# A change to a kernel

A Trainium2 kernel in raw Bass. Each change is traced through the code before it is run; then its result is given, and at the end why.

## The inputs

From the reference program:

~~~python
D_MODEL = 1024
BATCH = 1
SEQ = 256
DEPTH = 1
D_MIX = D_MODEL
D_CONV = D_MIX // 2
D_RET = D_MIX - D_CONV
N_RET_HEADS = 4
RET_HEAD_DIM = D_RET // N_RET_HEADS
CONV_WIDTH = 31
CHUNK = 128
D_FF = ((8 * D_MODEL // 3 + 255) // 256) * 256
D_PLE = 256
ROPE_BASE = 10000.0
EPS = 1e-6
D_IN = 2 * D_CONV + 4 * D_RET
GRID_W = 64
MEM_LEN = 256
HG_HEADS = 8
HG_DIM = 128
HG_WIDTH = HG_HEADS * HG_DIM
HG_CHUNK = 64
NA_HEADS = 8
NA_DIM = 64
NA_WIDTH = NA_HEADS * NA_DIM
NA_KH = 8
NA_KW = 16
CA_HEADS = 4
CA_DIM = 128
CA_WIDTH = CA_HEADS * CA_DIM
N_BRANCH = 3
D_FF_2 = 2816
CONV_W = 3
F_FLOOR = 1e-12
MASK_NEG = -1e30
IN_SIZES = (HG_WIDTH,) * 5 + (NA_WIDTH,) * 3 + (CA_WIDTH,) + (D_MODEL,) * N_BRANCH
IN_COLS = sum(IN_SIZES)
_drawn_inputs = setup_inputs
def setup_inputs(seed=0):
    out = dict(first_inputs(seed))
    for name, value in second_inputs(seed + 1).items():
        if name != "x":
            out[name + "_2"] = value
    return out
def setup_inputs(seed=0):
    import zlib
    import numpy as np
    out = dict(_drawn_inputs(seed))
    spreads = {}
    factors = {'mix_pre_norm': 4.206,
     'conv_dw_b': 4.367,
     'conv_ln_w': 7.924,
     'conv_ln_b': 8.0,
     'mix_post_norm': 7.139,
     'ffn_pre_norm': 7.204,
     'ffn_post_norm': 8.0,
     'ple_post_norm': 27.666,
     'norm_mix_2': 8.0,
     'hg_gnorm_2': 8.0,
     'na_rpb_2': 33.574,
     'mem_norm_2': 21.428,
     'norm_ffn_2': 19.438,
     'conv_b_2': 39.753,
     'norm_final_2': 21.562}
    for name, (base, spread) in spreads.items():
        noise = np.random.default_rng([zlib.crc32(name.encode()), seed]).standard_normal(out[name].shape)
        drawn = base * np.exp(spread * noise) if base else spread * noise
        out[name] = __import__('jax').numpy.asarray(drawn.astype(out[name].dtype))
    for name, factor in factors.items():
        out[name] = (out[name] * factor).astype(out[name].dtype)
    return out
~~~

## The kernel

This version passes the check below. Parts that the changes do not touch are left out, as marked.

~~~python
from contextlib import ExitStack
import numpy as np
import concourse.bass as bass
from concourse import mybir
P = 128
D = 1024
S = 256
KT = D // P
DC = 512
DFF = 2816
FT = DFF // P
CW = 31
SHARED = 16
EPS = 1e-6
# ... lines 15 to 19 left out
UNITS = 4
UB = 8
# ... lines 22 to 62 left out
        before = [m for m in RING if m < n and b in filled_banks(m) + read_banks(m)]
# ... lines 64 to 93 left out
STAT = {name: n for n, (name, _) in enumerate(STATS)}
ROOTS = [name for name, _ in STATS if name != "ln_mean"]
SQ_BEFORE = {name: sum(c for _, c in STATS[:n]) for n, (name, _) in enumerate(STATS)}
# ... lines 97 to 102 left out
GAINS = ("mix_pre", "mem", "mix_post", "ffn_pre", "ffn_post", "ple_post", "mix2", "ffn2", "final")
TOKEN_NORMS = [("mix_pre", 0), ("mix_pre", 1), ("mem", 0), ("mem", 1),
               ("mix_post", 0), ("ffn_pre", 0), ("mix_post", 1), ("ffn_pre", 1), ("ffn_post", 0), ("ffn_post", 1),
               ("ple_post", 0), ("ple_post", 1), ("mix2", 0), ("mix2", 1),
               ("ffn2", 0), ("ffn2", 1), ("final", 0), ("final", 1)]
NORM = {key: n for n, key in enumerate(TOKEN_NORMS)}
# ... lines 109 to 114 stand in the diff
def lo_count(u, who):
    return sum(1 for e in LO_ENGINE[:u + 1] if e == who)
def ahead_target(n):
    return min(NUNITS, FIRST_BLOCK[n] // UB + UNITS)
def split_target(n):
    return min(NUNITS, (FIRST_BLOCK[n + 1] - 1) // UB + UNITS)
def behind_target(n):
    return min(NUNITS, FIRST_BLOCK[n + 1] // UB + UNITS)
def freed_count(n, who):
    return sum(1 for f in FILLS[:n + 1] if f[3] == who)
def program(nc, x_tok, mem_tok, pt, wstream, wproj, vecs, gains, consts, rope_tab, decay_tab, rpb, out, toep):
    ctx = ExitStack()
    with ctx:
        def sb(name, shape):
            return ctx.enter_context(nc.sbuf_tensor(name, [P] + shape, F32))
        def sem(name):
            return ctx.enter_context(nc.semaphore(name))
# ... lines 132 to 134 left out
        def place(name, shape, dt=F32, offset=None):
            size = int(np.prod(shape)) * 4
            if offset is None:
                offset = top[0]
                top[0] += (size + 31) // 32 * 32
            assert offset + size <= base + 4 * SBUF_WORDS, (name, offset + size - base)
            return nc.alloc_sbuf_tensor_at(name, [P] + shape, dt, offset=offset)
        w_hi = place("w_hi", [UNITS, UB, P], R32)
        w_lo = place("w_lo", [UNITS, UB, P], R32)
        h_both = place("h", [KT, 2, S], R32)
        h = h_both[:].rearrange("p k b s -> p b k s")
        arena = (top[0] + 127) // 128 * 128
        top[0] = arena + 1024 * ARENA_KIB
        raw = place("raw", [RAW, 16, P])
        x = place("x", [2, D])
        y = place("y", [KT, S])
        sq = place("sq", [KT, S])
# ... lines 152 to 157 stand in the diff
        spare = place("spare", [16])
        gate_tmp = place("gate_tmp", [2, 2, S])
        prod_tmp = place("prod_tmp", [2, S])
        mem_k = place("mem_k", [CA, S])
        mem_v = place("mem_v", [2, DC])
        lb = place("lb", [6, 16])
        soft = place("soft", [2, 3, 2])
# ... lines 165 to 170 stand in the diff
        k_raw = at(13, "k_raw", RET, S)
        v_ret = at(17, "v_ret", 2, DC)
        g_ret = at(21, "g_ret", RET, S)
        o_ret = at(25, "o_ret", RET, S)
        s_ret = at(29, "s_ret", RET, 384)
# ... lines 176 to 181 left out
        diag = at(67, "diag", CW, P)
        mem = at(25, "mem", 2, D)
        mix = at(35, "mix", 2, KT, S, dt=R32)
        ff = at(0, "ff", 2, FT, S, dt=R32)
        w_ple = at(9, "w_ple", 2, D)
# ... lines 187 to 193 stand in the diff
        k_fb = at(16, "k_fb", 2, HG, S)
        q_bf = at(32, "q_bf", 2, HG, S)
        k_f, k_b, q_b, q_f = k_fb[:, 0], k_fb[:, 1], q_bf[:, 0], q_bf[:, 1]
        v_hg = at(48, "v_hg", 2, D)
        st_hg = at(56, "st_hg", HG, 4 * P)
# ... lines 199 to 216 left out
        y_tok = y[:].rearrange("p a s -> p (a s)").rearrange("p (t d) -> p t d", t=2)
        q_tok = sq[:].rearrange("p a s -> p (a s)").rearrange("p (t d) -> p t d", t=2)
# ... lines 219 to 222 left out
        acc = ctx.enter_context(nc.psum_tensor("acc", [P, 2, D], F32))
        acc4 = acc[:].rearrange("p t (b a s) -> p (t b) a s", b=2, a=2)
        sc = [acc[:, i // 2, 512 * (i % 2):512 * (i % 2) + 512] for i in range(4)]
        mix_keys = sem("mix_keys")
        load_x = [sem(f"load_x{i}") for i in range(2)]
# ... lines 228 to 230 left out
        load_gain = {name: sem("load_gain_" + name) for name in GAINS}
# ... lines 232 to 248 left out
        mean_ready = sem("mean_ready")
        dev_ready = sem("dev_ready")
        e_ready = sem("e_ready")
        t_full = sem("t_full")
# ... lines 253 to 261 left out
        gate_done = sem("gate_done")
        sq_ready = sem("sq_ready")
        stat_done = sem("stat_done")
        root_done = sem("root_done")
# ... lines 266 to 271 stand in the diff
        diag_conv = sem("diag_conv")
        diag_out = sem("diag_out")
        rope_ready = sem("rope_ready")
        sc_done = sem("sc_done")
# ... lines 276 to 310 left out
        out_ready = sem("out_ready")
# ... lines 312 to 326 left out
        def wait_summed(eng, name, j):
            eng.wait_ge(summed, WIDE_FILLS.index((name, j)) + 1)
        def flat(b):
            return b[:].rearrange("p a s -> p (a s)")
        def first_unit(name):
            return FIRST_BLOCK[fi(name)] // UB
        def end_unit(name):
            return FIRST_BLOCK[fi(name) + 1] // UB
        def wait_sum(eng, name, tt):
            if tt == 0:
                eng.wait_ge(acc_done, SUMS.index(name) + 1)
# ... lines 338 to 344 stand in the diff
        def gate_slot(name, j):
            return (freed_count(fi(name, j), "dve") - 1) % 2
        def wait_gate_slot(eng, name, j):
            d = freed_count(fi(name, j), "dve") - 1
# ... lines 349 to 366 left out
        def unit_of_raw(u):
            return raw[:, (u // 2) % RAW, UB * (u % 2):UB * (u % 2) + UB]
        def as_f32(v):
            return v.bitcast(F32)
        def partners(first, b):
            n = first.shape[-1] * (first.shape[1] if len(first.shape) == 3 else 1)
            return bass.AP(tensor=first.tensor, offset=first.offset,
                           ap=[first.ap[0], [2 * b, n // (2 * b)], [HG * S + b, 2], [1, b]])
        block = ctx.enter_context(nc.Block())
        @block.sync
        def _(sp):
# ... lines 378 to 387 stand in the diff
                        c = lo_count(2 * (n - RAW) + 1, who)
                        if c:
                            sp.wait_ge(lo_ready[who], c)
                if n == FIRST_BLOCK[fi("mhg", 1)] // 16:
                    sp.wait_ge(toep_row, 16)
                    sp.wait_ge(level_ready, 1 + len(LEVELS))
                    for half in range(2):
                        for hd in range(NA):
                            off = (hd * 15 + 5 - half) * P
                            src = bass.AP(tensor=toep.tensor, offset=toep.offset + off, ap=[[1, 64], [P, 6], [1, 64]])
                            sp.dma_start(toep_t[64 * half:64 * half + 64, hd].rearrange("p (d c) -> p d c", c=64),
                                         src).then_inc(toep_load, 16)
                sp.dma_start(raw[:, n % RAW], wstream[n]).then_inc(slot_ready[n % RAW], 16)
                if n == 0:
                    sp.dma_start(vec[:], vecs).then_inc(load_params, 16)
                    sp.dma_start(con[:, P:3 * P], consts[:, P:3 * P]).then_inc(load_params, 16)
                if n == 1:
                    sp.dma_start(mem[:], mem_tok).then_inc(load_mem, 16)
                    load_row("mem")
                if n == 6:
                    sp.dma_start(rope[:], rope_tab).then_inc(load_side, 16)
                    sp.dma_start(decay[:], decay_tab).then_inc(load_side, 16)
                    sp.dma_start(con[:, 3 * P:], consts[:, 3 * P:]).then_inc(load_side, 16)
                if n == FIRST_BLOCK[fi("wout")] // 16 + 2:
                    sp.wait_ge(sc_done, SC_RO + RET)
                    sp.dma_start(p_in[:], pt).then_inc(load_ple, 16)
                    sp.dma_start(w_ple[:], wproj).then_inc(load_ple, 16)
                if n == FIRST_BLOCK[fi("wout")] // 16 + 3:
                    sp.wait_ge(diag_conv, 5)
                    load_row("mix_post")
                    load_row("ffn_pre")
                if n == FIRST_BLOCK[fi("ff", 4)] // 16:
                    sp.wait_ge(pe_step, fill_step(fi("ff", 0)))
# ... lines 421 to 423 left out
                if n == FIRST_BLOCK[fi("wout2")] // 16:
                    sp.wait_ge(pe_step, fill_step(fi("mca", 3)))
                    load_row("ffn2")
                if n == FIRST_BLOCK[fi("up", 4)] // 16:
                    sp.wait_ge(pe_step, fill_step(fi("up", 0)))
                    load_row("final")
            for p in range(4):
                tt, half = divmod(p, 2)
                sp.wait_ge(out_ready, p + 1)
                sp.dma_start(out[:, tt, 512 * half:512 * half + 512], y_tok[:, tt, 512 * half:512 * half + 512]
                             ).then_inc(stored, 16)
            sp.wait_ge(stored, 64)
        @block.gpsimd
        def _(pool):
            chain = [0]
            def link(ins):
                chain[0] += 1
                ins.then_inc(pool_chain, 1)
                return chain[0]
# ... lines 443 to 450 left out
            def feed(target):
                for u in range(fed[0], target):
                    if LO_ENGINE[u] == "pool":
                        pool.wait_ge(hi_ready, u + 1)
                        nc.gpsimd.tensor_tensor(w_lo[:, u % UNITS], unit_of_raw(u), as_f32(w_hi[:, u % UNITS]),
                                                ALU.subtract).then_inc(lo_ready["pool"], 1)
                fed[0] = max(fed[0], target)
            feed(ahead_target(fi("mhg", 1)))
            pool.wait_ge(toep_load, 16 * 2 * NA)
            for half in range(2):
# ... lines 461 to 470 left out
                pool.wait_ge(toep_sel, half + 1)
            feed(NUNITS)
        @block.scalar
        def _(act):
            A = nc.scalar.activation
            chain = [0]
            fed = [0]
            def feed(target):
                for u in range(fed[0], target):
                    if u % 2 == 0:
                        act.wait_ge(slot_ready[(u // 2) % RAW], 16 * (u // 2 // RAW + 1))
                    if u >= UNITS:
                        act.wait_ge(pe_step, unit_step(u - UNITS))
                    nc.scalar.copy(w_hi[:, u % UNITS], unit_of_raw(u)).then_inc(hi_ready, 1)
                fed[0] = max(fed[0], target)
            def mean_square(name, tt, src, spare_out):
                n = NORM[name, tt]
                A(spare_out, src, ACT.Square, scale=1.0 / 32.0, accum_out=sums[:, 0, n:n + 1]).then_inc(mean_ready, 1)
            def deviation(name, tt):
                n = NORM[name, tt]
                act.wait_ge(mean_ready, n + 1)
                A(sums[:, 1, n:n + 1], sums[:, 0, n:n + 1], ACT.Sqrt, bias=eps[:, 0:1]).then_inc(dev_ready, 1)
            def sum_squares(stage, name, tt):
                wait_sum(act, stage, tt)
                mean_square(name, tt, acc[:, tt], q_tok[:, tt])
                deviation(name, tt)
            def x_squares(stage, name, tt):
# ... lines 498 to 503 stand in the diff
            def feed_next(stage, count):
                feed(end_unit(stage) + count)
            def root(name, n=S):
                act.wait_ge(stat_done, STAT[name] + 1)
                if STAT[name]:
                    act.wait_ge(stat_read, STAT[name])
                A(std[:, 0:n], st[:, 0:n], ACT.Sqrt, bias=eps[:, 0:1]).then_inc(root_done, 1)
            def prime(func):
                prime.count += 1
                A(spare[:, prime.count:prime.count + 1], spare[:, 0:1], func)
            prime.count = 0
            def level_keys(i):
                b = LEVELS[i]
                act.wait_ge(level_ready, i + 1)
                for half in range(2):
                    dst = k_mix[half].rearrange("p a s -> p (a s)").rearrange("p (n two b) -> p n two b", two=2, b=b)
                    nc.scalar.copy(dst, partners(k_f[:, 4 * half:4 * half + 4], b)).then_inc(mix_keys, 1)
# ... lines 521 to 529 left out
            def copy_fill(name, j, dst, func=None, view=None):
                wait_fill(name, j)
                src = bank(name, j)[:]
                if func is None:
                    nc.scalar.copy(dst, src).then_inc(freed["act"], 1)
                else:
                    A(dst, src, func).then_inc(freed["act"], 1)
            act.wait_ge(eps_ready, 2)
            prime(ACT.Sqrt)
            for tt in range(2):
                act.wait_ge(load_x[tt], 16)
# ... lines 541 to 553 left out
            def build_diag(group, t):
                for w in range(8 * group, min(8 * group + 8, CW)):
                    A(diag[:, w], mat("ident"), ACT.Identity, scale=col("dw_w", 4 * w + t)).then_inc(diag_ready, 1)
            for j in range(4):
                wait_fill("conv", j)
                wait_gate_slot(act, "conv", j)
                A(gate_tmp[:, gate_slot("conv", j), 0], bank("conv", j)[:, 1], ACT.Sigmoid).then_inc(gate_done, 1)
                build_diag(j, 2)
            act.wait_ge(lb_exp, 1)
            A(lb[:, 1], lb[:, 0], ACT.Exp).then_inc(lb_exp, 1)
# ... lines 564 to 567 left out
            for g in range(4):
                act.wait_ge(diag_conv, g + 1)
                if g == 3:
                    A(conv_y[:, 2], sc[3][:, 0:S], ACT.Identity, bias=col("dw_b", 2)).then_inc(diag_out, 1)
# ... lines 572 to 580 left out
            for hd in range(RET):
                act.wait_ge(sc_done, SC_RO + hd + 1)
                A(sq[:, 4 + hd], sc[hd][:, 0:S], ACT.Square).then_inc(ret_squares, 1)
                nc.scalar.copy(o_ret[:, hd], sc[hd][:, 0:S]).then_inc(o_copied, 1)
            for hd in range(RET):
                act.wait_ge(ret_stat, hd + 1)
                A(ret_inv[:, hd], sc[hd][:, 0:S], ACT.Sqrt, bias=eps[:, 0:1]).then_inc(ret_root, 1)
            act.wait_ge(conv_ready, 2)
            A(sq[:, 0:4], conv_y[:], ACT.Square).then_inc(sq_ready, 1)
# ... lines 590 to 596 left out
            for j in range(4):
                A(conv_y[:, j], conv_y[:, j], ACT.Silu, bias=col("ln_b", j), scale=col("ln_w", j)).then_inc(mix_full, 1)
# ... lines 599 to 624 left out
            for j in range(23):
                if j < 22:
# ... lines 627 to 629 left out
                    A(gate_tmp[:, gate_slot("ff", j), 0], bank("ff", j)[:, 0], ACT.Silu).then_inc(gate_done, 1)
# ... lines 631 to 646 left out
            def ple_gate(tt):
                wait_sum(act, "ple", tt)
                A(y_tok[:, tt], acc[:, tt], ACT.Sigmoid).then_inc(gate_done, 1)
# ... lines 650 to 676 left out
            for stage, f, k in (("hff", f_f, k_f), ("hfb", f_b, k_b)):
                for j in range(4):
                    wait_fill(stage, j)
                    A(f[:, 2 * j:2 * j + 2], bank(stage, j)[:], ACT.Sigmoid)
                    A(k[:, 2 * j:2 * j + 2], bank(stage, j)[:], ACT.Sigmoid, scale=-1.0).then_inc(freed["act"], 1)
# ... lines 682 to 686 left out
            def cross():
                prime(ACT.Sqrt)
                for g in range(4):
                    act.wait_ge(sc_done, SC_CROSS + g + 1)
                    nc.scalar.copy(st_hg[:, 2 * g:2 * g + 2, P:3 * P],
                                   sc[g][:].rearrange("p (a b) -> p a b", a=2)).then_inc(st_cross, 1)
            def hg_outputs():
                for g in range(5):
                    if g < 4:
                        act.wait_ge(sc_done, SC_HGO + g + 1)
                        o = sc[g][:].rearrange("p (a b) -> p a b", a=2)
                        A(hg_sq[:, 2 * g:2 * g + 2], o, ACT.Square).then_inc(hg_squares, 1)
                        nc.scalar.copy(o_hg[:, 2 * g:2 * g + 2], o).then_inc(o_copied, 1)
                    if g:
                        act.wait_ge(hg_stat, g)
                        A(hg_sq[:, 2 * g - 2:2 * g], sc[g - 1][:].rearrange("p (a b) -> p a b", a=2), ACT.Sqrt,
                          bias=eps[:, 0:1]).then_inc(hg_root, 1)
# ... lines 704 to 722 left out
            def att_exp(a):
                act.wait_ge(logits_ready, a + 1)
                for t in range(2):
                    if HEADS[a][0] == "na":
                        src, scale = probs[:, a % 2, t * S:t * S + S], 1.0
                    else:
                        src, scale = sc[a % 2][:, t * S:t * S + S], float(P) ** -0.5
                    ins = A(probs[:, a % 2, t * S:t * S + S], src, ACT.Exp, bias=soft[:, a % 2, 0, t:t + 1],
                            scale=scale, accum_out=soft[:, a % 2, 1, t:t + 1])
                ins.then_inc(exp_ready, 1)
            def att_turn(a):
# ... lines 734 to 736 left out
                nc.scalar.copy(probs_t[:, a % 2], sc[2][:]).then_inc(pt_ready, 1)
            def att_out(a):
# ... lines 739 to 742 left out
                if kind == "ca":
                    nc.scalar.copy(o_ca[:, 0, i], sc[3][:, 0:S]).then_inc(o_att, 1)
                else:
                    nc.scalar.copy(o_na[:, 0, i // 2], sc[3][:, 0:S]).then_inc(o_att, 1)
# ... lines 747 to 757 left out
            for i, (name, j) in enumerate(MERGE_FILLS):
                wait_fill(name, j)
                wait_gate_slot(act, name, j)
                A(gate_tmp[:, gate_slot(name, j), 0], bank(name, j)[:, 0], ACT.Tanh, scale=0.5).then_inc(gate_done, 1)
                if i >= 17:
                    merge_split(i - 17)
                att_slot(i + 1)
# ... lines 765 to 775 stand in the diff
            for j in range(24):
                if j < 22:
                    wait_fill("up", j)
                    wait_summed(act, "up", j)
                    if j >= 2:
                        act.wait_ge(up_full, j - 1)
                    for i in range(2):
                        ins = A(gate_tmp[:, j % 2, i], bank("up", j)[:, i], ACT.Identity,
                                bias=col("conv_b", 22 * i + j), scale=col("conv_w", 44 + 22 * i + j))
                    ins.then_inc(up_lin, 1)
                if 1 <= j <= 22:
                    i = j - 1
                    wait_read(act, "up", i)
                    A(gate_tmp[:, i % 2, 0], gate_tmp[:, i % 2, 0], ACT.Gelu_apprx_tanh).then_inc(gelu_done, 1)
                if j >= 2:
                    act.wait_ge(up_full, j - 1)
                    nc.scalar.copy(ff[:, 0, j - 2], prod_tmp[:, j % 2]).then_inc(f_hi, 1)
# ... lines 793 to 799 stand in the diff
            chain = [0]
            def link(ins):
                chain[0] += 1
                ins.then_inc(dve_chain, 1)
                return chain[0]
            def after(n):
                dve.wait_ge(dve_chain, n)
            def over(v, n):
                return v.unsqueeze(1).to_broadcast([P, n, S])
            def root(name, dst, n=S):
                dve.wait_ge(root_done, ROOTS.index(name) + 1)
# ... lines 811 to 813 left out
            def feed(target):
                for u in range(fed[0], target):
                    if LO_ENGINE[u] == "dve":
                        dve.wait_ge(hi_ready, u + 1)
                        V.tensor_tensor(w_lo[:, u % UNITS], unit_of_raw(u), as_f32(w_hi[:, u % UNITS]),
                                        ALU.subtract).then_inc(lo_ready["dve"], 1)
                fed[0] = max(fed[0], target)
# ... lines 821 to 826 left out
            def feed_next(stage, count):
                feed(end_unit(stage) + count)
            def wait_gain(name):
                dve.wait_ge(load_gain[name], 16)
            def inverse(name, tt):
                n = NORM[name, tt]
                dve.wait_ge(dev_ready, n + 1)
                after(link(V.reciprocal(sums[:, 2, n:n + 1], sums[:, 1, n:n + 1])))
                return sums[:, 2, n:n + 1]
            def sum_scaled(name, tt):
                dve.wait_ge(mean_ready, NORM[name, tt] + 1)
                return link(V.tensor_tensor(y_tok[:, tt], acc[:, tt], gain[name][:], ALU.mult))
            def post_add(name, tt, scaled):
                r = inverse(name, tt)
                after(scaled)
                V.scalar_tensor_tensor(out=x[:, tt], in0=y_tok[:, tt], scalar=r, in1=x[:, tt], op0=ALU.mult,
                                       op1=ALU.add).then_inc(x_ready, 1)
            def x_normed(stage, name, tt, signal):
                dve.wait_ge(x_ready, 2 * SUMS.index(stage) + tt + 1)
                normed(x, name, tt, signal)
            def normed(src, name, tt, signal):
# ... lines 848 to 855 stand in the diff
                                ALU.subtract).then_inc(freed["dve"], 1)
            def wait_gate(count):
                dve.wait_ge(gate_done, count)
# ... lines 859 to 870 stand in the diff
            V.tensor_tensor(lb[:, 0], logits, logits, ALU.subtract).then_inc(lb_exp, 1)
            seen, tap_of = [0] * 4, [0, 0, CW, SHARED]
            def tap(j):
                w = tap_of[j]
                tap_of[j] = w + 1
                src = conv_in[:, j, w:w + S]
                weight = col("dw_w", w * 4 + j)
                if w == (SHARED if j == 3 else 0):
                    seen[j] = link(V.tensor_scalar(conv_y[:, j], src, weight, col("dw_b", j), ALU.mult, ALU.add))
                    return
                after(seen[j])
                ins = V.scalar_tensor_tensor(out=conv_y[:, j], in0=src, scalar=weight, in1=conv_y[:, j],
                                             op0=ALU.mult, op1=ALU.add)
# ... lines 884 to 894 left out
            for j in range(4):
# ... lines 896 to 898 left out
                V.tensor_tensor(conv_in[:, j, CW - 1:], bank("conv", j)[:, 0], gate_tmp[:, gate_slot("conv", j), 0],
                                ALU.mult).then_inc(freed["dve"], 1)
                if j == 1:
                    wait_gain("mem")
# ... lines 903 to 908 left out
            def rope_of(i, t):
# ... lines 910 to 917 left out
                V.tensor_tensor(t[:], rope_a[:], rope_b[:], ALU.add).then_inc(rope_ready, 1)
# ... lines 919 to 929 left out
            V.tensor_scalar(lb[:, 5], lb[:, 4], -1.0, 1.0, ALU.mult, ALU.add).then_inc(lb_ready, 1)
# ... lines 931 to 937 left out
            for hd in range(RET):
                dve.wait_ge(sc_done, SC_RET + hd + 1)
                V.tensor_tensor(s_ret[:, hd], sc[hd][:, 0:384], decay[:, hd], ALU.mult).then_inc(s_ready, 1)
# ... lines 941 to 946 left out
            def ret_gate(g):
                after(ret_norm.done)
                o = o_ret[:, 2 * g:2 * g + 2]
                V.tensor_tensor(o, o, g_ret[:, 2 * g:2 * g + 2], ALU.mult).then_inc(ret_full, 1)
# ... lines 951 to 957 left out
            V.tensor_tensor(conv_y[:, 3], conv_y[:, 3], st[:, S:2 * S], ALU.add).then_inc(diag_out, 1)
# ... lines 959 to 964 left out
            V.tensor_copy(rstd[:, S:2 * S], st[:, 0:S]).then_inc(stat_read, 1)
            dve.wait_ge(stat_read, STAT["ln_mean"] + 1)
            V.tensor_tensor(conv_y[:], conv_y[:], over(rstd[:, S:2 * S], 4), ALU.subtract).then_inc(conv_ready, 1)
# ... lines 968 to 971 left out
            V.tensor_tensor(conv_y[:], conv_y[:], over(rstd[:, 0:S], 4), ALU.mult).then_inc(conv_ready, 1)
# ... lines 973 to 976 left out
            wait_gain("mix_post")
            wait_gain("ffn_pre")
            scaled = sum_scaled("mix_post", 0)
# ... lines 980 to 982 left out
            scaled = sum_scaled("mix_post", 1)
# ... lines 984 to 996 left out
            def add_halves(name, j):
                dve.wait_ge(pe_step, fill_step(fi(name, j)))
                b = wide(name, j)
                V.tensor_reduce(bank(name, j), b.rearrange("p i a s -> p i s a"), AX.X, ALU.add).then_inc(summed, 1)
            dve.wait_ge(toep_zero, 16)
            for j in range(23):
                if j < 22:
# ... lines 1004 to 1009 left out
                    V.tensor_tensor(prod_tmp[:, j % 2], bank("ff", j)[:, 1], gate_tmp[:, gate_slot("ff", j), 0],
                                    ALU.mult).then_inc(freed["dve"], 1)
# ... lines 1012 to 1014 left out
            wait_gain("ffn_post")
            scaled = sum_scaled("ffn_post", 0)
# ... lines 1017 to 1020 left out
            scaled = sum_scaled("ffn_post", 1)
# ... lines 1022 to 1027 left out
            wait_gain("ple_post")
            wait_gain("mix2")
            def ple_product(tt):
# ... lines 1031 to 1033 left out
                V.tensor_tensor(q_tok[:, tt], y_tok[:, tt], ple_p[:, tt], ALU.mult).then_inc(e_ready, 1)
                dve.wait_ge(e_ready, tt + 1)
                return link(V.tensor_tensor(y_tok[:, tt], q_tok[:, tt], gain["ple_post"][:], ALU.mult))
            scaled = [ple_product(0)]
# ... lines 1038 to 1058 left out
            for d, (stage, f, k, q) in enumerate((("hff", f_f, k_f, q_f), ("hfb", f_b, k_b, q_b))):
                for j in range(4):
                    feed_fill(stage, j)
                    wait_read(dve, stage, j)
# ... lines 1063 to 1067 left out
                    for t in (2 * j, 2 * j + 1):
                        c = d * 8 + t
                        scaled = link(V.tensor_scalar(k[:, t], k[:, t], lb[:, 5, c:c + 1], None, ALU.mult))
# ... lines 1071 to 1078 left out
                    ins = V.tensor_tensor(q[:, two], q_s[:, two], f[:, two], ALU.mult)
            ins.then_inc(level_ready, 1)
            dve.wait_ge(level_ready, 1)
            def masks(i):
                for g in range(4):
# ... lines 1084 to 1089 left out
                    for a in range(2):
                        src = sc[g][:, a * 256:a * 256 + 256].rearrange("p (b c) -> p b c", b=2)
                        ins = V.copy_predicated(dst[:, 4 * a:4 * a + 4:3], m2, src)
                    ins.then_inc(st_mask, 1)
            def grow(i):
# ... lines 1095 to 1108 left out
                V.tensor_tensor(ba[:, :, 0:1], ba[:, :, 0:1], bb_[:, :, 0:1], ALU.mult).then_inc(level_ready, 1)
                dve.wait_ge(level_ready, i + 2)
            for e, (name, j) in enumerate(SIDE_FILLS):
# ... lines 1112 to 1115 left out
                if e == CROSS_AFTER:
                    gated = []
                    for g in range(6):
# ... lines 1119 to 1124 left out
                        if 1 <= g < 5:
# ... lines 1126 to 1131 left out
                            V.tensor_tensor(o, o, root_g, ALU.mult).then_inc(hg_out, 1)
# ... lines 1133 to 1135 left out
            def att_logits(a):
# ... lines 1137 to 1142 left out
                if HEADS[a][0] == "na":
# ... lines 1144 to 1151 left out
                    src, scale = probs[:, par], -1.0
                else:
                    src, scale = sc[par][:], -float(P) ** -0.5
                n = link(V.tensor_reduce(soft[:, par, 0], src.rearrange("p (t j) -> p t j", t=2), AX.X, ALU.max))
                after(n)
                V.tensor_scalar(soft[:, par, 0], soft[:, par, 0], scale, None, ALU.mult).then_inc(logits_ready, 1)
# ... lines 1158 to 1165 left out
            def att_lo(a):
# ... lines 1167 to 1172 left out
                V.tensor_tensor(o[:, 1, t], sc[3][:, 0:S], as_f32(o[:, 0, t]), ALU.subtract).then_inc(att_ready, 1)
# ... lines 1174 to 1180 left out
            for i, (name, j) in enumerate(MERGE_FILLS):
# ... lines 1182 to 1188 left out
                if name == "mhg":
                    V.scalar_tensor_tensor(out=merged[:, j], in0=gv, scalar=1.0, in1=yv, op0=ALU.add,
                                           op1=ALU.mult).then_inc(freed["dve"], 1)
                else:
# ... lines 1193 to 1196 left out
                    V.scalar_tensor_tensor(out=prod_tmp[:, i % 2], in0=gv, scalar=1.0, in1=yv, op0=ALU.add,
                                           op1=ALU.mult).then_inc(freed["dve"], 1)
# ... lines 1199 to 1201 left out
                    ins = V.tensor_tensor(merged[:, j], merged[:, j], prod_tmp[:, i % 2], ALU.add)
                    if name == "mna":
                        ins.then_inc(merge_full, 1)
                    else:
                        added[i] = link(ins)
# ... lines 1207 to 1212 left out
            merge_lo(7)
            feed(end_unit("wout2"))
            wait_gain("ffn2")
            def half_added(tt):
                wait_sum(dve, "wout2", tt)
# ... lines 1218 to 1228 stand in the diff
            feed_next("wout2", 4)
            for j in range(24):
                if j < 22:
                    add_halves("up", j)
                    feed_behind("up", j)
                    dve.wait_ge(up_lin, j + 1)
                    b = bank("up", j)
                    for i in range(2):
                        t = gate_tmp[:, j % 2, i]
                        ct = 22 * i + j
                        n = link(V.scalar_tensor_tensor(out=t[:, 1:S], in0=b[:, i, 0:S - 1], scalar=col("conv_w", ct),
                                                        in1=t[:, 1:S], op0=ALU.mult, op1=ALU.add))
                    for i in range(2):
                        t = gate_tmp[:, j % 2, i]
                        ct = 22 * i + j
                        if i == 0:
                            after(n)
                        ins = V.scalar_tensor_tensor(out=t[:, 0:S - 1], in0=b[:, i, 1:S], scalar=col("conv_w", 88 + ct),
                                                     in1=t[:, 0:S - 1], op0=ALU.mult, op1=ALU.add)
# ... lines 1248 to 1250 left out
                if 1 <= j <= 22:
                    i = j - 1
                    dve.wait_ge(gelu_done, i + 1)
                    if i >= 2:
                        dve.wait_ge(ff_ready, 22 + i - 1)
                    V.tensor_tensor(prod_tmp[:, i % 2], gate_tmp[:, i % 2, 0], gate_tmp[:, i % 2, 1], ALU.mult
# ... lines 1257 to 1266 stand in the diff
            at_block = [0]
            PASSES = ((0, 0), (0, 1), (1, 0))
            def take(count=1):
                b = at_block[0]
                at_block[0] += count
                u = b // UB
                if b % UB == 0:
                    pe.wait_ge(lo_ready[LO_ENGINE[u]], lo_count(u, LO_ENGINE[u]))
                if count == 1:
                    return [w[:, u % UNITS, b % UB] for w in (w_hi, w_lo)]
                return [w[:, u % UNITS, b % UB:b % UB + count].rearrange("p a b -> p (a b)") for w in (w_hi, w_lo)]
            def step(ins, end):
                if end in STEP:
                    ins.then_inc(pe_step, 1)
# ... lines 1281 to 1289 left out
            def tile_out(dst, src, kts=KT, ready=None, turn=0):
                for n in range(kts):
                    kt = (n + turn) % kts
# ... lines 1293 to 1313 left out
            def token_pair(name, j, src, between=None):
                b = open_fill(name, j)
                start = at_block[0]
                ws = [take(2) for _ in range(KT)]
                for tt in range(2):
                    for kt in range(KT):
                        if between is not None and (tt, kt) in between:
                            between[tt, kt]()
                        for i, (wa, xa) in enumerate(PASSES):
                            last = mm(b[:, tt], src[:, xa, kt, tt * P:tt * P + P], ws[kt][wa],
                                      start=kt == 0 and i == 0, stop=kt == KT - 1 and i == 2)
                        if tt == 1:
                            step(last, start + 2 * kt + 2)
            def wait_turned(name, k):
                pe.wait_ge(freed["dve"], freed_count(fi(name + "_x", k), "dve"))
# ... lines 1329 to 1341 stand in the diff
                    t = (4 * q + c) * P
                    last = nc.tensor.transpose(b[:, c * P:c * P + P], src[:, tt, t:t + P], mat("ident"))
                last.then_inc(t_turned, 1)
            def stream(name, src, kts, ready, head=0, tail=4, ahead_of=None):
                first = first_unit(name)
# ... lines 1347 to 1353 stand in the diff
                            turn(ahead_of[place_in_order][0], k, x)
                    u = first + i
                    if 0 in tts:
                        pe.wait_ge(lo_ready[LO_ENGINE[u]], lo_count(u, LO_ENGINE[u]))
                    for tt in tts:
                        ready(i, tt)
                        for p, (a, b) in enumerate(((0, 0), (0, 1), (1, 0))):
                            w = (w_hi, w_lo)[a]
                            for g in range(2):
                                last = mm(acc[:, tt, 512 * g:512 * g + 512], src(b, i, tt),
                                          w[:, u % UNITS, 4 * g:4 * g + 4].rearrange("p a b -> p (a b)"),
                                          start=i == 0 and p == 0, stop=i == kts - 1 and p == 2)
                        if tt == 0 and i == kts - 1:
                            last.then_inc(acc_done, 1)
# ... lines 1368 to 1384 stand in the diff
            for j in range(4):
                pair("qk", j, h)
            def conv_taps(out, t, first, end, signal):
                for w in range(first, end):
                    if w % 8 == 0:
                        pe.wait_ge(diag_ready, CW * (t - 2) + min(w + 8, CW))
                    last = mm(out, diag[:, w], conv_in[:, t, w:w + S], start=w == first, stop=w == end - 1)
# ... lines 1392 to 1396 left out
            conv_taps(sc[3][:, 0:S], 2, 0, CW, True)
# ... lines 1398 to 1415 left out
            for hd in range(RET):
                pe.wait_ge(ret_squares, hd + 1)
                pe.wait_ge(o_copied, hd + 1)
                mm(sc[hd][:, 0:S], mat("m128"), sq[:, 4 + hd], start=True, stop=True).then_inc(ret_stat, 1)
            wait_turned("mem", 3)
# ... lines 1421 to 1444 left out
            def proj(k):
                b = flat(open_fill("proj", k))
                tt, half = divmod(k, 2)
# ... lines 1448 to 1462 left out
            def ff_kt(first, wide_name):
                def ready(i, tt):
                    if i == 0 and tt == 1:
                        wait_summed(pe, wide_name, 20)
                    if tt == 0:
                        pe.wait_ge(ff_ready, first + i + 1)
# ... lines 1469 to 1618 left out
            for i, (name, j) in enumerate(MERGE_FILLS):
                b = open_fill(name, j)
                tile_out(b[:, 0], h)
                if name == "mhg":
                    tile_out(b[:, 1], o_hg_s, ready=lambda kt: pe.wait_ge(hg_split, kt // 2 + 1))
# ... lines 1624 to 1641 left out
def host_layout(inputs):
# ... lines 1643 to 1658 left out
    def add(*tiles):
# ... lines 1660 to 1702 left out
    half = P // 2
# ... lines 1704 to 1729 left out
def kernel(**inputs):
# ... lines 1731 to 1736 left out
    toep = nc.dram_tensor("toep", (NA * 15, P), F32, kind="Internal").ap()
# ... lines 1738 to 1741 left out
~~~

## The check

Each version is built for the chip and then run in the instruction-level simulator with its race detector on. The run must end, and the outputs must be finite and agree with the reference within bounds. A version can fail by a data race, a semaphore race, a deadlock, NaN or inf, wrong values, a read of memory that it has not written, or a refusal by the build. The simulator fills memory that was never written with NaN and refuses most reads of bytes that still belong to an earlier tile. The race detector takes semaphore waits and drains, with what follows from them, as order. Queue order serves between TensorE's matmuls and transposes, except in the row-tile case below; on another engine it does not order a compute instruction's write after an earlier compute instruction's read, whatever the distance. It also counts as data races, when nothing orders them, two engines on one PSUM bank and 32-partition quadrant, reads included; two matmuls from different row tiles of one tiling mode into one bank and quadrant; and two Pool instructions in which different Q7 cores both read or both write the same 16 partitions, the cores being counted from each operand's start partition. A wait on an engine's compute instruction covers its earlier compute instructions. Most reads of SBUF or PSUM bytes last written under another tensor's name are refused, padding included.

## Change 1, to the kernel above

~~~diff
--- before.py
+++ after.py
@@ -109,6 +109,13 @@
 SUMS = ("wout", "down", "ple", "wout2", "down2")
 NORMED = ("first", "mem", "wout", "ple", "wout2")
 TURNS = ("first", "mem", "wout", "down", "ple", "wout2")
+BY_HALF = ("first", "wout2")
+HALVED = ("wout2", "down2")
+def turned_part(name, k):
+    if name in BY_HALF:
+        q, tt = divmod(k, 2)
+        return tt, q
+    return divmod(k, 2)
 CONST = {"ident": 0, "m512": P, "m128": 2 * P, "mask": 3 * P}
 LEVELS = [1, 2, 4, 8, 16, 32, 64]
 NCONST = 3 * P + len(LEVELS) * P
@@ -152,6 +159,7 @@
         vec = place("vec", [NVEC])
         con = place("con", [NCONST])
         rstd = place("rstd", [2 * S])
+        part = place("part", [len(HALVED), 4])
         std = place("std", [S])
         sums = place("sums", [3, len(TOKEN_NORMS)])
         eps = place("eps", [1])
@@ -165,6 +173,7 @@
         def at(kib, name, *shape, dt=F32):
             assert 1024 * kib + 4 * np.prod(shape) <= 1024 * ARENA_KIB, name
             return place(name, list(shape), dt, offset=arena + int(1024 * kib))
+        pre_row = at(41, "pre_row", D)
         conv_in = at(0, "conv_in", 4, CW - 1 + S)
         conv_y = at(5, "conv_y", 4, S)
         q_raw = at(9, "q_raw", RET, S)
@@ -187,7 +196,7 @@
         p_in = at(17, "p_in", 2, S)
         ple_p = at(75, "ple_p", 2, D)
         gain = {name: at(kib, "gain_" + name, D)
-                for name, kib in (("mix_pre", 41), ("mem", 45), ("mix_post", 67), ("ffn_pre", 71), ("ffn_post", 44), ("ple_post", 67), ("mix2", 71),
+                for name, kib in (("mem", 45), ("mix_post", 67), ("ffn_pre", 71), ("ffn_post", 44), ("ple_post", 67), ("mix2", 71),
                                   ("ffn2", 80), ("final", 72))}
         f_f = at(0, "f_f", HG, S)
         f_b = at(8, "f_b", HG, S)
@@ -266,6 +275,12 @@
         eps_ready = sem("eps_ready")
         stat_read = sem("stat_read")
         x_ready = sem("x_ready")
+        x_half = sem("x_half")
+        acc_half = sem("acc_half")
+        part_ready = sem("part_ready")
+        part_eps = sem("part_eps")
+        ones_ready = sem("ones_ready")
+        pre_spread = sem("pre_spread")
         pad_ready = sem("pad_ready")
         conv_ready = sem("conv_ready")
         diag_ready = sem("diag_ready")
@@ -338,7 +353,7 @@
             else:
                 eng.wait_ge(pe_step, unit_step(end_unit(name) - 1))
         def turned_h(name, k, part):
-            tt, q = divmod(k, 2)
+            tt, q = turned_part(name, k)
             return (mem_n if name == "mem" else h)[:, part, 4 * q:4 * q + 4, tt * P:tt * P + P]
         def turned_bank(name, k):
             return flat(bank(name + "_x", k)).rearrange("p (c t) -> p c t", t=P)
@@ -378,10 +393,11 @@
             def load_row(name):
                 row = bass.AP(tensor=gains.tensor, offset=gains.offset + GAINS.index(name) * D, ap=[[0, P], [1, D]])
                 sp.dma_start(gain[name][:], row).then_inc(load_gain[name], 16)
+            row = bass.AP(tensor=gains.tensor, offset=gains.offset + GAINS.index("mix_pre") * D, ap=[[D, 1], [1, D]])
+            sp.dma_start(pre_row[0:1], row).then_inc(load_gain["mix_pre"], 16)
+            sp.dma_start(x[:, 0], x_tok[:, 0]).then_inc(load_x[0], 16)
             sp.dma_start(con[:, 0:P], consts[:, 0:P]).then_inc(load_ident, 16)
-            for tt in range(2):
-                sp.dma_start(x[:, tt], x_tok[:, tt]).then_inc(load_x[tt], 16)
-            load_row("mix_pre")
+            sp.dma_start(x[:, 1], x_tok[:, 1]).then_inc(load_x[1], 16)
             for n in range(NSLOTS):
                 if n >= RAW:
                     for who in ("dve", "pool"):
@@ -498,6 +514,18 @@
                 act.wait_ge(x_ready, 2 * SUMS.index(stage) + tt + 1)
                 mean_square(name, tt, x[:, tt], q_tok[:, tt])
                 deviation(name, tt)
+            def x_half_squares(stage, half):
+                h = HALVED.index(stage)
+                act.wait_ge(x_half, 2 * h + half + 1)
+                c = slice(512 * half, 512 * half + 512)
+                n = NORM[{"wout2": "ffn2", "down2": "final"}[stage], 1]
+                total = sums[:, 0, n:n + 1] if half else part[:, h, 0:1]
+                A(q_tok[:, 1, c], x[:, 1, c], ACT.Square, scale=1.0 / 32.0, accum_out=total
+                  ).then_inc(mean_ready if half else part_ready, 1)
+                if half:
+                    act.wait_ge(mean_ready, n + 1)
+                    act.wait_ge(part_eps, h + 1)
+                    A(sums[:, 1, n:n + 1], total, ACT.Sqrt, bias=part[:, h, 1:2]).then_inc(dev_ready, 1)
             def turned_hi(stage, k):
                 act.wait_ge(t_turned, 4 * TURNS.index(stage) + k + 1)
                 nc.scalar.copy(turned_h(stage, k, 0), turned_bank(stage, k)).then_inc(t_hi, 1)
@@ -765,11 +793,13 @@
             merge_split(7)
             prime(ACT.Sqrt)
             feed(end_unit("wout2"))
+            feed_next("wout2", 1)
             x_squares("wout2", "ffn2", 0)
+            x_half_squares("wout2", 0)
+            turned_hi("wout2", 0)
+            x_half_squares("wout2", 1)
+            turned_hi("wout2", 1)
             feed_next("wout2", 2)
-            turned_hi("wout2", 0)
-            x_squares("wout2", "ffn2", 1)
-            turned_hi("wout2", 1)
             turned_hi("wout2", 2)
             turned_hi("wout2", 3)
             feed_next("wout2", 4)
@@ -793,7 +823,8 @@
             prime(ACT.Sqrt)
             feed(end_unit("down2"))
             x_squares("down2", "final", 0)
-            x_squares("down2", "final", 1)
+            x_half_squares("down2", 0)
+            x_half_squares("down2", 1)
         @block.vector
         def _(dve):
             V = nc.vector
@@ -848,8 +879,23 @@
                 r = inverse(name, tt)
                 for half in range(2):
                     c = slice(512 * half, 512 * half + 512)
-                    V.scalar_tensor_tensor(out=y_tok[:, tt, c], in0=src[:, tt, c], scalar=r, in1=gain[name][:, c],
+                    g = acc[:, 0, c] if name == "mix_pre" else gain[name][:, c]
+                    V.scalar_tensor_tensor(out=y_tok[:, tt, c], in0=src[:, tt, c], scalar=r, in1=g,
                                            op0=ALU.mult, op1=ALU.mult).then_inc(signal, 1)
+            def half_summed(stage, half):
+                h = HALVED.index(stage)
+                if half:
+                    wait_sum(dve, stage, 1)
+                else:
+                    dve.wait_ge(acc_half, h + 1)
+                c = slice(512 * half, 512 * half + 512)
+                scale = 0.5 if stage == "wout2" else 1.0
+                V.scalar_tensor_tensor(out=x[:, 1, c], in0=acc[:, 1, c], scalar=scale, in1=x[:, 1, c], op0=ALU.mult,
+                                       op1=ALU.add).then_inc(x_half, 1)
+            def half_eps(stage):
+                h = HALVED.index(stage)
+                dve.wait_ge(part_ready, h + 1)
+                V.tensor_scalar(part[:, h, 1:2], part[:, h, 0:1], EPS, None, ALU.add).then_inc(part_eps, 1)
             def turned_lo(stage, k):
                 dve.wait_ge(t_hi, 4 * TURNS.index(stage) + k + 1)
                 V.tensor_tensor(turned_h(stage, k, 1), turned_bank(stage, k), as_f32(turned_h(stage, k, 0)),
@@ -859,12 +905,16 @@
             gates = [0]
             V.memset(spare[:, 0:1], 1.0).then_inc(eps_ready, 1)
             V.memset(eps[:], EPS).then_inc(eps_ready, 1)
-            wait_gain("mix_pre")
+            V.memset(rstd[0:1, 0:P], 1.0).then_inc(ones_ready, 1)
+            dve.wait_ge(pre_spread, 1)
             for tt in range(2):
                 dve.wait_ge(load_x[tt], 16)
                 normed(x, "mix_pre", tt, t_full)
-            for k in range(4):
-                turned_lo("first", k)
+            turned_lo("first", 0)
+            turned_lo("first", 1)
+            feed(1)
+            turned_lo("first", 2)
+            turned_lo("first", 3)
             feed(ahead_target(0))
             dve.wait_ge(load_params, 32)
             logits = vec[:, VEC["lb"]:VEC["lb"] + 16]
@@ -1218,11 +1268,14 @@
                 V.scalar_tensor_tensor(out=x[:, tt], in0=acc[:, tt], scalar=0.5, in1=x[:, tt], op0=ALU.mult,
                                        op1=ALU.add).then_inc(x_ready, 1)
             half_added(0)
+            feed_next("wout2", 1)
+            half_summed("wout2", 0)
             x_normed("wout2", "ffn2", 0, t_full)
-            half_added(1)
-            feed_next("wout2", 1)
+            half_eps("wout2")
+            half_summed("wout2", 1)
             turned_lo("wout2", 0)
-            x_normed("wout2", "ffn2", 1, t_full)
+            dve.wait_ge(x_half, 2)
+            normed(x, "ffn2", 1, t_full)
             turned_lo("wout2", 1)
             turned_lo("wout2", 2)
             turned_lo("wout2", 3)
@@ -1257,10 +1310,22 @@
                                     ).then_inc(up_full, 1)
             feed(end_unit("down2"))
             wait_gain("final")
-            for tt in range(2):
-                wait_sum(dve, "down2", tt)
-                V.tensor_tensor(x[:, tt], x[:, tt], acc[:, tt], ALU.add).then_inc(x_ready, 1)
-                x_normed("down2", "final", tt, out_ready)
+            wait_sum(dve, "down2", 0)
+            V.tensor_tensor(x[:, 0], x[:, 0], acc[:, 0], ALU.add).then_inc(x_ready, 1)
+            x_normed("down2", "final", 0, out_ready)
+            scaled = []
+            for half in range(2):
+                c = slice(512 * half, 512 * half + 512)
+                half_summed("down2", half)
+                if half == 0:
+                    half_eps("down2")
+                dve.wait_ge(x_half, 3 + half)
+                scaled.append(link(V.tensor_tensor(y_tok[:, 1, c], x[:, 1, c], gain["final"][:, c], ALU.mult)))
+            r = inverse("final", 1)
+            for half in range(2):
+                c = slice(512 * half, 512 * half + 512)
+                after(scaled[half])
+                V.tensor_scalar(y_tok[:, 1, c], y_tok[:, 1, c], r, None, ALU.mult).then_inc(out_ready, 1)
         @block.tensor
         def _(pe):
             mm = nc.tensor.matmul
@@ -1329,13 +1394,13 @@
             def h_turned(name):
                 def ready(kt):
                     if kt % 4 == 0:
-                        wait_turned(name, 2 + kt // 4)
+                        wait_turned(name, 1 + kt // 2 if name in BY_HALF else 2 + kt // 4)
                 return ready
             def turn(name, k, src):
                 b = flat(open_fill(name + "_x", k))
-                tt, q = divmod(k, 2)
+                tt, q = turned_part(name, k)
                 if name in NORMED:
-                    pe.wait_ge(t_full, 4 * NORMED.index(name) + k + 1)
+                    pe.wait_ge(t_full, 4 * NORMED.index(name) + 2 * tt + q + 1)
                 else:
                     pe.wait_ge(x_ready, 2 * SUMS.index(name) + tt + 1)
                 for c in range(4):
@@ -1347,7 +1412,9 @@
                 assert at_block[0] == UB * first
                 order = [(i, (tt,)) for tt in range(2) for i in range(head)]
                 order += [(i, (0, 1)) for i in range(head, kts - tail)]
-                order += [(i, (tt,)) for tt in range(2) for i in range(kts - tail, kts)]
+                order += [(i, (0,)) for i in range(kts - tail, kts)]
+                last_units = range(kts - 3 if name in HALVED else kts, kts)
+                order += [(i, (1,)) for i in range(kts - tail, kts) if i not in last_units]
                 for place_in_order, (i, tts) in enumerate(order):
                     if ahead_of is not None and place_in_order in ahead_of:
                         for k in ahead_of[place_in_order][1]:
@@ -1368,17 +1435,35 @@
                     if 1 in tts:
                         at_block[0] += UB
                         step(last, at_block[0])
+                for g in range(2):
+                    for i in last_units:
+                        u = first + i
+                        for p, (a, b) in enumerate(((0, 0), (0, 1), (1, 0))):
+                            w = (w_hi, w_lo)[a]
+                            last = mm(acc[:, 1, 512 * g:512 * g + 512], src(b, i, 1),
+                                      w[:, u % UNITS, 4 * g:4 * g + 4].rearrange("p a b -> p (a b)"),
+                                      start=False, stop=i == kts - 1 and p == 2)
+                        if g:
+                            at_block[0] += UB
+                            step(last, at_block[0])
+                    if g == 0 and name in HALVED:
+                        last.then_inc(acc_half, 1)
             def wait_stat(name):
                 if STAT[name]:
                     pe.wait_ge(stat_read, STAT[name])
             def warm(n, where):
                 for _ in range(4 * n):
                     mm(where, mat("ident"), mat("ident"), start=True, stop=True)
+            pe.wait_ge(ones_ready, 1)
+            pe.wait_ge(load_gain["mix_pre"], 16)
+            for half in range(2):
+                last = mm(sc[half][:], rstd[0:1, 0:P], pre_row[0:1, 512 * half:512 * half + 512], start=True, stop=True)
+            last.then_inc(pre_spread, 1)
             pe.wait_ge(load_ident, 16)
-            warm(5, sc[0][:, 0:P])
+            warm(4, sc[2][:, 0:P])
             for k in range(4):
                 turn("first", k, y_tok)
-            warm(1, sc[0][:, 0:P])
+            warm(1, sc[2][:, 0:P])
             pe.wait_ge(load_params, 32)
             for j in range(4):
                 pair("conv", j, h, ready=h_turned("first"))
~~~

### Trace

1. The diff by hunk.
- Constants: `BY_HALF`, `HALVED`, `turned_part`. SBUF: `part` [2,4], 32 bytes; `pre_row` at arena 41 KiB replaces `gain["mix_pre"]` there.
- Six semaphores: `x_half`, `acc_half`, `part_ready`, `part_eps`, `ones_ready`, `pre_spread`.
- `turned_h` and `turn` index through `turned_part`. SP loads one row of the mix_pre gain and reorders the x and ident loads.
- ACT: `x_half_squares`, a new order around wout2, and the last norm by halves.
- DVE: gain of mix_pre read from `acc[:, 0]`; `half_summed`, `half_eps`; a `feed(1)`; new wout2 and down2 sequences.
- PE: `h_turned` and `t_full` thresholds; `stream` finishes the last three units of tt 1 by column halves for wout2 and down2; two K=1 matmuls spread the gain; warm-up moves to `sc[2]`.

2. The gain spread. DVE writes `rstd[0:1, 0:P]` and increments `ones_ready`; PE waits for 1 and for `load_gain["mix_pre"]` at 16. The matmuls contract one partition, lhsT [1,128] and rhs [1,512], into `sc[0]` and `sc[1]`, which are `acc[:, 0, 0:512]` and `acc[:, 0, 512:]`. Only row 0 of `pre_row` is read, and row 0 is what the DMA wrote. Matmuls complete in program order, as the Trainium skill's TensorE page has it, so `pre_spread` on the second covers both. DVE waits `pre_spread` before `normed`. In `normed` in0 is SBUF and in1 is PSUM, so there is one PSUM tensor input, which is legal.

3. Does a PE write meet DVE's read of `acc[:, 0]` in its bank? The warm-ups now go to `sc[2]`, `acc[:, 1, 0:512]`, another bank. Later writes to `sc[0]` come after `turn("first", 3)`, whose threshold is 2*1+1+1 = 4 of `t_full`, so after all four normed reads. DVE's later overwriting of `rstd` follows `pre_spread`. Closed.

4. Turn order. For "first", k = 0,1,2,3 maps to (tt,q) = (0,0),(1,0),(0,1),(1,1). `t_full` thresholds are 1,3,2,4, matching `normed`, which increments tt-major then half. `h_turned` waits for k=1 at kt 0 (both tt of q 0) and k=3 at kt 4. That covers `h[:, :, 0:4]` and then 4:8. DVE issues both `normed` calls before `turned_lo("first", 0)`, so the wait for 3 in turn 1 is met. The wait used by the "up" fills is left out.

5. The stream. wout2 has kts 8 if `merged` has KT blocks: order is units 0-3 both, 4-7 for tt 0, unit 4 for tt 1; then g 0 over 5,6,7, then g 1 over 5,6,7 with the steps. `at_block` still advances once per unit in order, so `pe_step` counts are unchanged. For other stages `last_units` is empty and the order is as before. Skipped `ready(i, 1)` for the last three units: their tt 0 pass already called `ready(i, 0)`; the printed `ff_kt` has a tt 1 wait only at i 0. wout2's `ready` is left out. Does DVE read a bank that PE writes? `acc_half` comes after the last g 0 matmul, and g 1 writes the other bank; the second half waits on the last unit's step. Ordered.

6. wout2 feeds. ACT's `feed_next("wout2", 1)` needs the step of unit end-4, which is the tt 1 pass of unit kts-4; that pass needs nothing from ACT or DVE beyond what was issued. DVE's matching feed waits only for `hi_ready`. No cycle.

7. The wout2 statistics. `x_half` goes 1, 2. ACT squares half 0 into `part[:, 0, 0:1]` and increments `part_ready`; DVE adds EPS into `part[:, 0, 1:2]`; ACT waits `mean_ready` and `part_eps`, then takes Sqrt(total + part + EPS). The sum is right: each half gives x²/1024. On DVE, `half_eps` precedes `half_summed(.., 1)`, then `turned_lo(.., 0)`; ACT does `x_half_squares(0)`, `turned_hi(0)`, `x_half_squares(1)`, so every wait finds its increment issued earlier. `dve.wait_ge(x_half, 2)` covers both halves before `normed`. No fault there.

8. The removed increments. The old `half_added(1)` did `.then_inc(x_ready, 1)`; the new path increments only `x_half`. Who counts on `x_ready`? The threshold in `x_squares` and `x_normed` is `2 * SUMS.index(stage) + tt + 1`, and `SUMS` is unchanged. By the passing numbering, wout, down and ple bring two each: 6. `half_added(0)` makes 7. No tt 1 increment follows, so the count stays 7 through the up loop.

9. At down2: DVE does `wait_sum(dve, "down2", 0)`, then the add with `x_ready` +1, giving 8. Then `x_normed("down2", "final", 0, out_ready)` waits for 2*4+0+1 = 9. ACT's `x_squares("down2", "final", 0)` also waits for 9. Could anything else raise it? The only later sums are `half_summed("down2", ..)`, which increments `x_half` and stands behind the blocked wait on DVE. A spare hidden increment would have let the passing code's waits through early, so the numbering above is taken as exact.

10. Consequence: ACT stops before `mean_square`, DVE stops in `x_normed`, `out_ready` stays 0, and SP stops at `sp.wait_ge(out_ready, 1)`. PE finishes its stream. Nothing can move again.

11. Remaining places. The final product by halves waits `x_half` 3 and 4, links `scaled`, and each `out_ready` would total 4, so values would be right if reached. `part` is read only in columns 0 and 1, both written. Local names `h` in the helpers are function-local and do not touch the tensor.

12. Weighing. The spread, the turn order and the halved stream close on the printed waits, except for wout2's `ready` and the wait of the "up" fills, which are left out. The `x_ready` shortfall, 8 against 9, holds on every schedule. The forecast is a hang at the last norm, with no data race seen on the way there.

Verdict before the run: it deadlocks (chance of passing: 4 in 100).

### Result

The version deadlocked.

~~~text
DeadlockException: Deadlock detected!
simulate(): machine quiescent with 12 timeline(s) still parked — deadlock:
  Core 0: DVE is stuck at I-4187 (EventSemaphore, just before kernel.py:865): x_ready (Sem155) is 8 and must be >= 9. Everything found on this core that adds to it has run; DVE I-4185 (TensorTensor, kernel.py:1314) is the last in program order.
  Core 0: ACT is stuck at I-2456 (Activation, kernel.py:504): x_ready (Sem155) is 8 and must be >= 9. Everything found on this core that adds to it has run; DVE I-4185 (TensorTensor, kernel.py:1314) is the last in program order.
  Core 0: SP is stuck at I-566 (DMACopy, kernel.py:449): out_ready (Sem204) is 0 and must be >= 1. DVE I-4190 (TensorScalarPtr, kernel.py:883) would add 1, but comes 2 instructions after I-4187, where DVE is stuck; 3 more instructions would add to it.
  Core 0: PL is stuck at I-10760 (EventSemaphore, just after kernel.py:471): barrier_Pool_Activation_PE_DVE_SP_gather (Sem96) is 1 and must be >= 4. ACT I-10751 (Drain, just after kernel.py:528) would add 1, but comes 7 instructions after I-2456, where ACT is stuck; 2 more in
~~~

## Trying a fix

Steps 8 to 10 found this fault: `x_ready` is 8 and `x_squares` and `x_normed` wait for 9 at down2. The wout2 tt 1 sum now counts on `x_half`, so both thresholds must drop by one there. `turn` uses the formula only for "down", which stays right.

~~~diff
--- before.py
+++ after.py
@@ -512,5 +512,5 @@
                 deviation(name, tt)
             def x_squares(stage, name, tt):
-                act.wait_ge(x_ready, 2 * SUMS.index(stage) + tt + 1)
+                act.wait_ge(x_ready, 2 * SUMS.index(stage) + tt + 1 - (stage == "down2"))
                 mean_square(name, tt, x[:, tt], q_tok[:, tt])
                 deviation(name, tt)
@@ -874,5 +874,5 @@
                                        op1=ALU.add).then_inc(x_ready, 1)
             def x_normed(stage, name, tt, signal):
-                dve.wait_ge(x_ready, 2 * SUMS.index(stage) + tt + 1)
+                dve.wait_ge(x_ready, 2 * SUMS.index(stage) + tt + 1 - (stage == "down2"))
                 normed(x, name, tt, signal)
             def normed(src, name, tt, signal):
~~~

The down2 tt 0 add itself brings `x_ready` to 8, so both waits still cover that write to `x[:, 0]`, and wout2 keeps its threshold of 7. The tail then runs for the first time: `x_half` reaches 3 and 4, `part_eps` 2, `dev_ready` 18 and `out_ready` 4, all as awaited. The remaining risk is a hidden race in that tail or an `x_ready` wait in a left-out line; neither looks likely. Chance of passing: 87 in 100.

The patched version passed the check.

The pass confirms that a threshold of 8 releases both waits at down2 and that the tail behind them completes; the patched version was not run on a chip. The patch cures the fault and gives up no overlap, only the uniform formula, which now carries a stage-name exception. "both thresholds must drop by one there" is too strong: the missing increment of `x_ready` could be restored after wout2's second half instead, with the thresholds left as they were. Neither hunk was run alone.

## Why change 1 failed

The rule that decides the case comes from the code: a cumulative threshold such as `2 * SUMS.index(stage) + tt + 1` holds only while the increments of the earlier stages add up to what the formula assumes. Before the change, `half_added(1)` supplied the second one of wout2. A chip would hang too, since no instruction supplies the missing increment; the Trainium skill's page on debugging hangs names unsatisfiable semaphore waits as a cause. This was not run on a chip.

The trace in hindsight. The forecast was right. Step 8 decided it by asking who still adds to `x_ready` after the removed `half_added(1)`; step 9 carried the shortfall to down2, and step 10 named SP's stop at `out_ready`.

The base of 6 in step 8 rested partly on left-out lines, inferred from the threshold formula; the message, with all increments found already run, settles it. Step 5 left wout2's `ready` open, and step 4 the wait of the "up" fills; neither stopped the run before the last norm, and the patched version, which leaves them as they were, passed. That pass also bears out step 11, which expected right values once the tail was reached.

To carry over. When a change splits or moves a step that incremented a semaphore with cumulative thresholds, recount that semaphore at every later stage, not only at the rewritten one: here the missing increment at wout2 stopped the kernel only at down2.
